# A change to a kernel

A Trainium2 kernel in Tile for eight cores. Each change is traced through the code before it is run; then its result is given, and at the end why.

## The inputs

From the reference program:

~~~python
D_MODEL = 1024
BATCH = 1
SEQ = 512
DEPTH = 1
D_MIX = D_MODEL
SSM_WIDTH = D_MIX // 4
POOL_WIDTH = D_MIX // 4
ATT_WIDTH = D_MIX // 2
N_PROJ = SSM_WIDTH + POOL_WIDTH + 3 * ATT_WIDTH
SSM_GROUP = 16
SSM_GROUPS = SSM_WIDTH // SSM_GROUP
SSM_STATE = 64
SSM_DT_MIN = 1e-3
SSM_DT_MAX = 1e-1
POOL_WINDOWS = (2, 4, 8, 16)
POOL_GROUP = POOL_WIDTH // len(POOL_WINDOWS)
ATT_HEAD_DIM = 64
ATT_HEADS = ATT_WIDTH // ATT_HEAD_DIM
MOBA_BLOCK = 256
MOBA_TOPK = 3
MOBA_Q_CHUNK = 32
REL_BUCKETS = 32
REL_MAX_DIST = 128
MOE_GROUPS = 4
MOE_EXPERTS_PER_GROUP = 4
MOE_EXPERTS = MOE_GROUPS * MOE_EXPERTS_PER_GROUP
MOE_TOPK = 2
D_EXPERT = D_MODEL // 4
RMS_EPS = 1e-6
NEG_INF = -1e30
kernel_name = 'hybrid_s5_pool_moba_hmoe'
~~~

The reference program's inputs, by name, type and shape, before any split over the cores:

~~~text
x: bfloat16 [1, 512, 1024]
rel_bias: bfloat16 [32, 8]
norm1_g: bfloat16 [1, 1024]
w_in: bfloat16 [1, 1024, 2048]
ssm_a_re: bfloat16 [1, 16, 64]
ssm_a_im: bfloat16 [1, 16, 64]
ssm_log_dt: bfloat16 [1, 16]
ssm_b_re: bfloat16 [1, 16, 64, 16]
ssm_b_im: bfloat16 [1, 16, 64, 16]
ssm_c_re: bfloat16 [1, 16, 16, 64]
ssm_c_im: bfloat16 [1, 16, 16, 64]
ssm_d: bfloat16 [1, 256]
ssm_glu_w: bfloat16 [1, 256, 256]
ssm_glu_b: bfloat16 [1, 256]
pool_w: bfloat16 [1, 4, 64, 64]
pool_b: bfloat16 [1, 256]
pool_scale: bfloat16 [1, 256]
w_out: bfloat16 [1, 1024, 1024]
norm2_g: bfloat16 [1, 1024]
moe_group_w: bfloat16 [1, 1024, 4]
moe_group_b: bfloat16 [1, 4]
moe_router_w: bfloat16 [1, 4, 1024, 4]
moe_router_b: bfloat16 [1, 4, 4]
moe_w_gate: bfloat16 [1, 16, 1024, 256]
moe_w_up: bfloat16 [1, 16, 1024, 256]
moe_w_down: bfloat16 [1, 16, 256, 1024]
final_norm_g: bfloat16 [1024]
~~~

## The kernel

This version passes the check below.

~~~python
import ml_dtypes
import numpy as np
import concourse.bass as bass
from concourse import mybir
ET = mybir.EngineType
F32 = mybir.dt.float32
F32R = mybir.dt.float32r
BF = mybir.dt.bfloat16
FP = mybir.dt.float16
A = mybir.AluOpType
AF = mybir.ActivationFunctionType
AX = mybir.AxisListType
CORES = ("core_a", "core_b", "hbm")
GROUPS = [list(range(8))]
SEQ, D = 512, 1024
ROUND = 12582912.0
NEG = -1e30
def input_shard_spec():
    return {
        "rel_bias": (None, CORES),
        "ssm_a_re": (None, CORES, None),
        "ssm_a_im": (None, CORES, None),
        "ssm_log_dt": (None, CORES),
        "ssm_b_re": (None, CORES, None, None),
        "ssm_b_im": (None, CORES, None, None),
        "ssm_c_re": (None, CORES, None, None),
        "ssm_c_im": (None, CORES, None, None),
        "ssm_d": (None, CORES),
        "moe_w_gate": (None, CORES, None, None),
        "moe_w_up": (None, CORES, None, None),
        "moe_w_down": (None, CORES, None, None),
    }
def _t5_bucket(n):
    n = np.maximum(n, 0)
    nf = np.maximum(n, 1).astype(np.float32)
    large = 16 + (np.log(nf / np.float32(16)) / np.float32(np.log(8.0)) * np.float32(16)).astype(np.int32)
    return np.where(n < 16, n, np.minimum(large, 31))
def _constants():
    ident = np.eye(128, dtype=np.float32)
    n = 511 - np.arange(640)
    onehot = np.zeros((33, 640), np.float32)
    onehot[_t5_bucket(n), np.arange(640)] = (n >= 0)
    onehot[32] = (n < 0)
    band = np.zeros((8, 128, 3, 128), np.float32)
    ti = np.arange(128)[:, None]
    to = np.arange(128)[None, :]
    for c in range(8):
        win = 2 ** (1 + c // 2)
        lagd = to - ti
        band[c, :, 0] = ((lagd >= 0) & (lagd < win)) / np.minimum(to + 1, win) - (lagd == 0)
        band[c, :, 1] = ((lagd >= 0) & (lagd < win)) / win - (lagd == 0)
        band[c, :, 2] = ((lagd + 128) < win) / win
    misc = np.zeros((128, 384), np.float32)
    misc[:, 0:128] = 1000.0 + np.arange(128) % 32
    p = np.arange(128)
    misc[:64, 128:256] = np.arange(64)[:, None] < (p % 64)[None, :]
    misc[:, 256:384] = (p % 64)[:, None] == (p % 64)[None, :]
    bf = ml_dtypes.bfloat16
    return dict(ident=ident, identb=ident.astype(bf), onehot=onehot.astype(bf), band=band.reshape(1024, 384), misc=misc,
                tidx=np.arange(SEQ, dtype=np.float32)[None])
def kernel(tc, ins, outs):
    nc = tc.nc
    V, S, T, G, Y = nc.vector, nc.scalar, nc.tensor, nc.gpsimd, nc.sync
    K = {k: nc.inline_tensor(v, name="cst_" + k) for k, v in _constants().items()}
    with tc.sbuf_pool(name="sb", bufs=1) as P, tc.psum_pool(name="ps", bufs=8) as PS, \
            tc.tile_pool(name="dr", bufs=1, space=bass.MemoryType.DRAM) as DR, \
            tc.manual_schedule(engines={ET.PE, ET.DVE, ET.Activation, ET.Pool}):
        def sb(shape, dt, name, tag=None):
            return P.tile(shape, dt, name=name, tag=tag or name)
        def ps(shape=(128, 512), dt=F32, name="bank"):
            return PS.tile(list(shape), dt, name=name, tag="bank")
        x_t = [sb([128, D], BF, f"x{i}") for i in range(4)]
        xr = ins["x"][0].rearrange("(i p) d -> i p d", p=128)
        w_in = sb([128, 8, 256], BF, "w_in")
        wsrc = ins["w_in"][0].rearrange("(c p) n -> p c n", p=128)
        ident = sb([128, 128], F32, "ident")
        g1r = sb([8, 128], BF, "g1r")
        wz = sb([128, 512], BF, "wz")
        V.memset(wz[:], 0.0)
        pid = Y.partition_id()
        rb = sb([32, 1], BF, "rb")
        onehot = sb([33, 640], BF, "onehot")
        identb = sb([128, 128], BF, "identb")
        S.dma_start(out=identb[:], in_=K["identb"][:])
        S.dma_start(out=g1r[:], in_=ins["norm1_g"][0].rearrange("(c p) -> c p", c=8))
        S.dma_start(out=x_t[1][:], in_=xr[1])
        Y.dma_start(out=x_t[0][:], in_=xr[0])
        pid = Y.partition_id()
        rb = sb([32, 1], BF, "rb")
        onehot = sb([33, 640], BF, "onehot")
        Y.dma_start(out=w_in[:, :, 0:64], in_=wsrc[:, :, bass.ds(pid * 64 + 512, 64)])
        Y.dma_start(out=w_in[:, :, 64:96], in_=wsrc[:, :, bass.ds(pid * 32, 32)])
        Y.dma_start(out=w_in[:, :, 96:128], in_=wsrc[:, :, bass.ds(pid * 32 + 256, 32)])
        Y.dma_start(out=w_in[:, :, 128:192], in_=wsrc[:, :, bass.ds(pid * 64 + 1024, 64)])
        Y.dma_start(out=w_in[:, :, 192:256], in_=wsrc[:, :, bass.ds(pid * 64 + 1536, 64)])
        Y.dma_start(out=x_t[2][:], in_=xr[2])
        Y.dma_start(out=x_t[3][:], in_=xr[3])
        Y.dma_start(out=ident[:], in_=K["ident"][:])
        vpid = V.partition_id()
        prm = sb([128, 3], BF, "prm")
        for g in range(2):
            G.dma_start(out=prm[64 * g:64 * g + 64, 2:3],
                        in_=ins["ssm_log_dt"][0:1, g:g + 1].broadcast_to([64, 1]))
        G.dma_start(out=prm[:, 0:1], in_=ins["ssm_a_re"][0].rearrange("g p -> (g p)").unsqueeze(1))
        G.dma_start(out=prm[:, 1:2], in_=ins["ssm_a_im"][0].rearrange("g p -> (g p)").unsqueeze(1))
        G.dma_start(out=rb[:], in_=ins["rel_bias"][:, :])
        G.dma_start(out=onehot[:], in_=K["onehot"][:])
        tidx = sb([128, SEQ], F32, "tidx")
        Y.dma_start(out=tidx[:], in_=K["tidx"][:].broadcast_to([128, SEQ]))
        rbl = sb([33, 128], BF, "rbl")
        G.memset(rbl[32:33, :], NEG)
        mhalf = sb([128, 4], F32, "mhalf")
        G.memset(mhalf[:], -0.5)
        bnat = sb([128, 2, 16], BF, "bnat")
        bn = [sb([128, 128], F32, f"bn{i}") for i in range(2)]
        cn = [sb([128, 128], BF, f"cn{i}") for i in range(2)]
        dvec = sb([128, 1], BF, "dvec")
        for t in (*bn, *cn, dvec):
            G.memset(t[:], 0.0)
        G.dma_start(out=bnat[:, 0, :], in_=ins["ssm_b_re"][0].rearrange("g p h -> (g p) h"))
        G.dma_start(out=bnat[:, 1, :], in_=ins["ssm_b_im"][0].rearrange("g p h -> (g p) h"))
        for i, nm in enumerate(("ssm_c_re", "ssm_c_im")):
            for g in range(2):
                G.dma_start(out=cn[i][64 + 16 * g:80 + 16 * g, 64 * g:64 * g + 64], in_=ins[nm][0, g])
        G.dma_start(out=dvec[64:96, :], in_=ins["ssm_d"][0].unsqueeze(1))
        band = sb([128, 3, 128], F32, "band")
        Y.dma_start(out=band[:].rearrange("p a b -> p (a b)"), in_=K["band"][bass.ds(pid * 128, 128), :])
        gluw = sb([128, 2, 256], BF, "gluw")
        poolw = sb([128, 2, 256], BF, "poolw")
        watt = sb([128, 6, D], BF, "watt")
        wpl = sb([128, 2, D], BF, "wpl")
        G.memset(poolw[:], 0.0)
        gsrc = ins["ssm_glu_w"][0].rearrange("(r q e) n -> q r e n", q=2, e=16)
        asrc = ins["w_out"][0, 512:1024, :].rearrange("(r q e) n -> q r e n", q=4, e=16)
        ssrc = ins["w_out"][0, 0:256, :].rearrange("(r q e) n -> q r e n", q=2, e=16)
        for q in range(4):
            Y.dma_start(out=watt[:, q], in_=asrc[q])
        for q in range(2):
            Y.dma_start(out=gluw[:, q], in_=gsrc[q])
        pwd = sb([128, 2, 64], BF, "pwd")
        psrc = ins["pool_w"][0].rearrange("g c d -> (g c) d").rearrange("(r q e) d -> q r e d", q=2, e=16)
        for q in range(2):
            Y.dma_start(out=pwd[:, q], in_=psrc[q])
        for q in range(2):
            Y.dma_start(out=watt[:, 4 + q], in_=ssrc[q])
        Y.dma_start(out=wpl[:], in_=ins["w_out"][0, 256:512, :].rearrange("(j p) n -> p j n", j=2))
        vp = sb([14, 128], BF, "vp")
        Y.dma_start(out=vp[0:8, :], in_=ins["norm2_g"][0].rearrange("(c p) -> c p", c=8))
        Y.dma_start(out=vp[8:10, :].rearrange("q (r e) -> q r e", e=16),
                    in_=ins["ssm_glu_b"][0].rearrange("(r q e) -> q r e", q=2, e=16))
        Y.dma_start(out=vp[10:12, :], in_=ins["pool_b"][0].rearrange("(j p) -> j p", j=2))
        Y.dma_start(out=vp[12:14, :], in_=ins["pool_scale"][0].rearrange("(j p) -> j p", j=2))
        rt = sb([40, 512], BF, "rt")
        Y.dma_start(out=rt[0:8, :], in_=ins["moe_group_w"][0].rearrange("(c p) g -> c (p g)", c=8))
        Y.dma_start(out=rt[8:40, :], in_=ins["moe_router_w"][0].rearrange("g (c p) e -> (g c) (p e)", c=8))
        rbn = sb([128, 20], BF, "rbn")
        Y.dma_start(out=rbn[:, 0:4], in_=ins["moe_group_b"][0:1, :].broadcast_to([128, 4]))
        Y.dma_start(out=rbn[:, 4:20], in_=ins["moe_router_b"].rearrange("o g e -> o (g e)").broadcast_to([128, 16]))
        misc = sb([128, 384], F32, "misc")
        Y.dma_start(out=misc[:], in_=K["misc"][:])
        g2n = sb([128, 512], BF, "g2n")
        gfn = sb([128, 512], BF, "gfn")
        for h in range(2):
            Y.dma_start(out=g2n[64 * h:64 * h + 64, :], in_=ins["norm2_g"][0:1, 512 * h:512 * h + 512].broadcast_to([64, 512]))
        wg = sb([128, 2, 8, 256], BF, "wg")
        wu = sb([128, 2, 8, 256], BF, "wu")
        wd = sb([128, 4, D], BF, "wd")
        for e in range(2):
            Y.dma_start(out=wg[:, e], in_=ins["moe_w_gate"][0, e].rearrange("(c p) f -> p c f", p=128))
            Y.dma_start(out=wu[:, e], in_=ins["moe_w_up"][0, e].rearrange("(c p) f -> p c f", p=128))
        Y.dma_start(out=wd[:], in_=ins["moe_w_down"][0].rearrange("e (k f) d -> f (e k) d", f=128))
        for h in range(2):
            Y.dma_start(out=gfn[64 * h:64 * h + 64, :], in_=ins["final_norm_g"][512 * h:512 * h + 512].unsqueeze(0).broadcast_to([64, 512]))
        identh = sb([128, 128], FP, "identh")
        onesf = sb([128, 128], F32, "onesf")
        onesb = sb([128, 128], BF, "onesb")
        G.memset(onesf[:], 1.0)
        G.tensor_copy(identh[:], ident[:])
        G.tensor_copy(onesb[:], onesf[:])
        xT = sb([128, 8, SEQ], BF, "xT")
        ss = sb([128, 4], F32, "ss")
        junk = sb([128, D], BF, "junk")
        g1f = sb([128, 8], F32, "g1f")
        t = ps()
        for _ in range(8):
            T.matmul(t[:], wz[:, 0:128], wz[:], start=True, stop=True)
        t = ps((128, 8), BF)
        T.transpose(t[:], g1r[:], identb[0:8, 0:8])
        V.tensor_copy(g1f[:], t[:])
        whi = sb([128, 8, 256], BF, "whi")
        wlo = sb([128, 8, 256], BF, "wlo")
        p1, p2 = ps(), ps()
        def warm(n):
            t = ps()
            for _ in range(n):
                T.matmul(t[:], wz[:, 0:128], wz[:], start=True, stop=True)
        def scale_hi(eng, h, c):
            cs = slice(128 * h, 128 * h + 128)
            if eng is S:
                S.mul(whi[:, c, cs], w_in[:, c, cs], g1f[:, c:c + 1])
            else:
                V.tensor_scalar(whi[:, c, cs], w_in[:, c, cs], g1f[:, c:c + 1], None, A.mult)
        def scale_lo(h, c):
            cs = slice(128 * h, 128 * h + 128)
            V.scalar_tensor_tensor(wlo[:, c, cs], w_in[:, c, cs], g1f[:, c:c + 1], whi[:, c, cs], A.mult, A.subtract)
        def flip(i):
            t = ps((128, 8, 128), BF)
            for c in range(8):
                T.transpose(t[:, c], x_t[i][:, 128 * c:128 * c + 128], identb[:])
            V.tensor_copy(xT[:, :, 128 * i:128 * i + 128], t[:])
        def proj(h, s, cr=range(8)):
            cs = slice(128 * h, 128 * h + 128)
            ts = slice(256 * s, 256 * s + 256)
            pp = (p1, p2)[h]
            for c in cr:
                T.matmul(pp[:, ts], whi[:, c, cs], xT[:, c, ts], start=(c == 0), stop=False)
                T.matmul(pp[:, ts], wlo[:, c, cs], xT[:, c, ts], start=False, stop=(c == 7))
        def square(i):
            S.activation(junk[:], x_t[i][:], AF.Square, accum_out=ss[:, i:i + 1])
        pf = sb([128, 24], F32, "pf")
        def col(i):
            return pf[:, i:i + 1]
        square(0)
        S.activation(col(2), prm[:, 2:3], AF.Exp)
        flip(0)
        warm(2)
        V.tensor_copy(rbl[0:32, :], rb[:].broadcast_to([32, 128]))
        V.tensor_copy(pf[:, 0:2], prm[:, 0:2])
        flip(1)
        square(1)
        for c in range(8):
            scale_hi(S, 0, c)
        V.tensor_scalar(col(3), col(0), col(2), None, A.mult)
        V.tensor_scalar(col(4), col(1), col(2), 1.0 / (2 * np.pi), A.mult, A.mult)
        S.activation(col(5), col(3), AF.Tanh, scale=0.5)
        frow = sb([128, 640], BF, "frow")
        fp1, fp2 = ps(), ps((128, 128))
        T.matmul(fp1[:], rbl[:], onehot[:, 0:512], start=True, stop=True)
        T.matmul(fp2[:], rbl[:], onehot[:, 512:640], start=True, stop=True)
        warm(2)
        S.copy(frow[:, 0:512], fp1[:])
        S.copy(frow[:, 512:640], fp2[:])
        scr = DR.tile([128, 640], BF, name="scr")
        G.dma_start(out=scr[:], in_=frow[:])
        toep = sb([128, 512], BF, "toep")
        sap = scr[:]
        G.dma_start(out=toep[:], in_=bass.AP(sap.tensor, sap.offset + 127, [[639, 128], [1, 512]]))
        for c in range(8):
            scale_lo(0, c)
        for c in range(8):
            scale_hi(S, 1, c)
        proj(0, 0)
        V.tensor_scalar(col(10), col(4), ROUND, ROUND, A.add, A.subtract)
        V.tensor_scalar(col(6), col(5), -1.0, 1.0, A.mult, A.add)
        for c in range(2):
            scale_lo(1, c)
        V.tensor_sub(col(11), col(4), col(10))
        V.reciprocal(col(7), col(6))
        for c in range(2, 5):
            scale_lo(1, c)
        flip(2)
        V.scalar_tensor_tensor(col(8), col(5), 2.0, col(7), A.mult, A.mult)
        for c in range(5, 8):
            scale_lo(1, c)
        flip(3)
        for i in (2, 3):
            square(i)
        proj(1, 0)
        V.tensor_scalar(col(9), col(8), 1.0, None, A.add)
        V.tensor_mul(col(17), col(0), col(0))
        lc = [sb([128, 128], BF, f"lc{i}") for i in range(3)]
        proj(0, 1)
        ph = sb([128, SEQ], F32, "ph")
        phk = sb([128, SEQ], F32, "phk")
        fr = [sb([128, SEQ], F32, f"fr{i}") for i in range(2)]
        cosT = sb([128, SEQ], BF, "cosT")
        sinT = sb([128, SEQ], BF, "sinT")
        V.tensor_scalar(ph[:], tidx[:], col(4), None, A.mult)
        V.tensor_scalar(ss[:], ss[:], 1.0 / D, 1e-6, A.mult, A.add)
        V.tensor_scalar(phk[:], ph[:], ROUND, ROUND, A.add, A.subtract)
        V.tensor_sub(fr[0][:], ph[:], phk[:])
        V.scalar_tensor_tensor(col(17), col(1), col(1), col(17), A.mult, A.add)
        TWO_PI = 6.2831850
        S.activation(col(12), col(11), AF.Sin, scale=TWO_PI)
        S.activation(col(13), col(11), AF.Sin, scale=TWO_PI / 2)
        S.activation(sinT[:], fr[0][:], AF.Sin, scale=TWO_PI)
        rstd = sb([128, 4], F32, "rstd")
        G.tensor_tensor(rstd[:], ss[:], mhalf[:], A.pow)
        dvf = sb([128, 1], F32, "dvf")
        G.tensor_copy(dvf[:], dvec[:])
        diagd = sb([128, 128], F32R, "diagd")
        G.tensor_scalar(diagd[:], ident[:], dvf[:, 0:1], None, A.mult)
        bandr = sb([128, 3, 128], F32R, "bandr")
        G.tensor_copy(bandr[:], band[:])
        ph2 = sb([128, SEQ], F32, "ph2")
        phk2 = sb([128, SEQ], F32, "phk2", tag="phk")
        V.tensor_scalar(ph2[:], fr[0][:], 0.25, None, A.add)
        V.reciprocal(col(18), col(17))
        V.tensor_scalar(phk2[:], ph2[:], ROUND, ROUND, A.add, A.subtract)
        V.scalar_tensor_tensor(col(14), col(13), 2.0, col(13), A.mult, A.mult)
        V.tensor_sub(fr[1][:], ph2[:], phk2[:])
        S.activation(cosT[:], fr[1][:], AF.Sin, scale=TWO_PI)
        S.activation(col(21), col(2), AF.Exp, scale=0.0)
        proj(1, 1, range(3))
        rb_ = ps()
        for i in range(4):
            T.matmul(rb_[:, 128 * i:128 * i + 128], rstd[:, i:i + 1].broadcast_to([128, 128]), ident[:], start=True, stop=True)
        rbc = sb([128, SEQ], F32, "rbc")
        S.copy(rbc[:], rb_[:])
        proj(1, 1, range(3, 8))
        V.tensor_mul(col(16), col(9), col(12))
        V.tensor_mul(col(15), col(14), col(9))
        V.tensor_sub(col(15), col(8), col(15))
        V.tensor_mul(col(19), col(16), col(1))
        V.tensor_mul(col(20), col(15), col(1))
        V.scalar_tensor_tensor(col(19), col(15), col(0), col(19), A.mult, A.add)
        V.scalar_tensor_tensor(col(20), col(16), col(0), col(20), A.mult, A.subtract)
        V.tensor_mul(col(19), col(19), col(18))
        V.tensor_mul(col(20), col(20), col(18))
        btmp = sb([128, 2, 16], F32, "btmp")
        V.tensor_scalar(btmp[:, 0], bnat[:, 1], col(20), None, A.mult)
        V.tensor_scalar(btmp[:, 1], bnat[:, 0], col(20), None, A.mult)
        for g in range(2):
            r = slice(64 * g, 64 * g + 64)
            c = slice(64 + 16 * g, 80 + 16 * g)
            V.scalar_tensor_tensor(bn[0][r, c], bnat[r, 0], pf[r, 19:20], btmp[r, 0], A.mult, A.subtract)
            V.scalar_tensor_tensor(bn[1][r, c], bnat[r, 1], pf[r, 19:20], btmp[r, 1], A.mult, A.add)
        lb = [sb([128, 128], F32R, f"lb{i}") for i in range(2)]
        for i in range(2):
            t = ps((128, 128))
            T.transpose(t[:], bn[i][:], ident[:])
            S.copy(lb[i][:], t[:])
        gq = sb([128, SEQ], F32R, "gq")
        V.tensor_mul(gq[:], p1[:], rbc[:])
        br, bi = ps(), ps()
        T.matmul(br[:], lb[0][:], gq[:], start=True, stop=True)
        T.matmul(bi[:], lb[1][:], gq[:], start=True, stop=True)
        bur = sb([128, SEQ], BF, "bur")
        bui = sb([128, SEQ], BF, "bui")
        S.copy(bur[:], br[:])
        S.copy(bui[:], bi[:])
        for i in range(2):
            t = ps((128, 128), BF)
            T.transpose(t[:], cn[i][:], identb[:])
            if i == 0:
                S.copy(lc[0][:], t[:])
            S.mul(lc[1 + i][:], t[:], -1.0)
        kv = sb([128, SEQ], F32R, "kv")
        V.scalar_tensor_tensor(kv[:], p2[:], 0.125, rbc[:], A.mult, A.mult)
        cat = sb([128, SEQ], FP, "cat")
        m = [sb([128, SEQ], BF, f"m{i}") for i in range(4)]
        wr = sb([128, SEQ], BF, "wr")
        wi = sb([128, SEQ], BF, "wi")
        zr = sb([128, SEQ], BF, "zr")
        zi = sb([128, SEQ], BF, "zi")
        m2 = [sb([128, SEQ], BF, f"n{i}") for i in range(4)]
        rbb = col(9).broadcast_to([128, SEQ])
        nm = sb([128, 4], F32, "nm")
        sm = sb([128, 4], F32, "sm")
        rs = sb([128, 4], F32, "rs")
        pT = sb([128, 4, SEQ], FP, "pT")
        pe = [sb([128, 512], FP, f"pe{i}") for i in range(4)]
        sps = {}
        def score(i):
            n = 128 * (i + 1)
            sps[i] = ps()
            T.matmul(sps[i][:, :n], identb[:], toep[:, 512 - n:], start=True, stop=False)
            T.matmul(sps[i][:, :n], gq[0:64, 128 * i:128 * i + 128], kv[0:64, :n], start=False, stop=True)
        def soft(i):
            n = 128 * (i + 1)
            V.reduce_max(nm[:, i:i + 1], sps[i][:, :n], AX.X, negate=True)
            S.activation(pe[i][:, :n], sps[i][:, :n], AF.Exp, bias=nm[:, i:i + 1], accum_out=sm[:, i:i + 1])
        def turn(i):
            V.reciprocal(rs[:, i:i + 1], sm[:, i:i + 1])
            t = ps((128, 4, 128), FP)
            for j in range(i + 1):
                T.transpose(t[:, j], pe[i][:, 128 * j:128 * j + 128], identh[:])
            S.copy(pT[:, :i + 1, 128 * i:128 * i + 128], t[:, :i + 1])
        av = sb([128, 4, 64], FP, "av")
        def mix(i):
            t = ps((128, 64))
            for j in range(i + 1):
                T.matmul(t[:], pT[:, j, 128 * i:128 * i + 128], vk[:, j], start=(j == 0), stop=(j == i))
            S.mul(av[:, i], t[:], rs[:, i:i + 1])
        def back(i):
            T.transpose(att[:, 128 * i:128 * i + 128], av[:, i], identh[:])
        plr = sb([128, SEQ], F32, "plr")
        S.copy(plr[96:128, :], p1[96:128, :])
        V.tensor_mul(m[0][:], bur[:], cosT[:])
        G.tensor_mul(m[3][:], bur[:], sinT[:])
        V.tensor_mul(m[1][:], bui[:], sinT[:])
        G.tensor_mul(m[2][:], bui[:], cosT[:])
        G.tensor_sub(wi[:], m[2][:], m[3][:])
        score(3)
        V.tensor_add(wr[:], m[0][:], m[1][:])
        score(2)
        soft(3)
        score(1)
        vkp = ps((128, 4, 64))
        for j in range(4):
            T.transpose(vkp[:, j], kv[64:128, 128 * j:128 * j + 128].bitcast(F32), ident[64:128, 64:128])
        score(0)
        soft(2)
        V.tensor_tensor_scan(zr[:], rbb, wr[:], 0.0, A.mult, A.add)
        turn(3)
        vk = sb([128, 4, 64], FP, "vk")
        soft(1)
        S.activation(vk[:], vkp[:], AF.Copy, scale=8.0)
        turn(2)
        V.tensor_tensor_scan(zi[:], rbb, wi[:], 0.0, A.mult, A.add)
        plp = ps((128, 4, 32))
        for j in range(4):
            T.transpose(plp[:, j], plr[96:128, 128 * j:128 * j + 128], ident[96:128, 96:128])
        plt = sb([128, 4, 32], F32R, "plt")
        mix(3)
        soft(0)
        turn(1)
        V.tensor_mul(m2[0][:], zr[:], cosT[:])
        G.tensor_mul(m2[3][:], zi[:], cosT[:])
        mix(2)
        turn(0)
        V.tensor_tensor(plt[:], plp[:], rstd[:].unsqueeze(2).broadcast_to([128, 4, 32]), A.mult)
        pp = ps()
        for j in range(4):
            o = pp[96:128, 128 * j:128 * j + 128]
            T.matmul(o, plt[:, j], bandr[:, 1 if j else 0], start=True, stop=(j == 0))
            if j:
                T.matmul(o, plt[:, j - 1], bandr[:, 2], start=False, stop=True)
        yp_ = ps()
        T.matmul(yp_[:], diagd[:], gq[:], start=True, stop=False)
        V.tensor_mul(m2[2][:], zr[:], sinT[:])
        T.matmul(yp_[:], lc[0][:], m2[0][:], start=False, stop=False)
        mix(1)
        att = ps((64, 512), FP)
        back(3)
        mix(0)
        back(2)
        V.tensor_mul(m2[1][:], zi[:], sinT[:])
        back(1)
        back(0)
        S.copy(cat[96:128, :], pp[96:128, :])
        V.tensor_copy(cat[0:64, :], att[:])
        T.matmul(yp_[:], lc[2][:], m2[2][:], start=False, stop=False)
        T.matmul(yp_[:], lc[1][:], m2[1][:], start=False, stop=False)
        T.matmul(yp_[:], lc[2][:], m2[3][:], start=False, stop=True)
        S.copy(cat[64:96, :], yp_[64:96, :])
        for g in range(4):
            G.tensor_copy(poolw[32 * g:32 * g + 32, :, 64 * g:64 * g + 64], pwd[32 * g:32 * g + 32])
        gwp = sb([128, 2, 2, 8, 16], BF, "gwp")
        for q in range(2):
            G.tensor_copy(gwp[:, q], gluw[:, q].rearrange("p (r q e) -> p q r e", q=2, e=16))
        ub = sb([64, 128], BF, "ub")
        G.tensor_copy(ub[:], misc[0:64, 128:256])
        rc = sb([128, 8, 64], FP, "rc")
        with tc.collective(replica_groups=GROUPS, shared_outs=[rc[:]], sems=1) as cc:
            cc.remote_dma_broadcast_einops(rc[:], cat[:], remote_sem=cc.sems[0], sizes=dict(e=16, t=64),
                                           rearrange="R (q e) (S t) -> S (R e) q t")
            cc.wait_inc(cc.sems[0], 16, acquire=[rc[:]])
        t = ps((128, 14), BF)
        T.transpose(t[:], vp[:], identb[0:14, 0:14])
        vt = sb([128, 14], F32, "vt")
        V.tensor_copy(vt[:], t[:])
        hb = sb([128, 2], F32, "hb")
        V.tensor_scalar(hb[:], vt[:, 8:10], 0.5, None, A.mult)
        t = ps((128, 20, 8), BF)
        rtv = rt[:].rearrange("k (p e) -> k e p", e=4)
        for e in range(4):
            T.transpose(t[:, 5 * e:5 * e + 5].rearrange("p b c -> p (b c)"), rtv[:, e], identb[0:40, 0:40])
        rwg = sb([128, 20, 8], F32, "rwg")
        V.tensor_tensor(rwg[:], t[:], vt[:, 0:8].unsqueeze(1).broadcast_to([128, 20, 8]), A.mult)
        rbias = sb([128, 4, 5], F32, "rbias")
        V.tensor_copy(rbias[:, :, 0], rbn[:, 0:4])
        V.tensor_copy(rbias[:, :, 1:5], rbn[:, 4:20].rearrange("p (g e) -> p e g", e=4))
        xown = sb([128, 8, 64], BF, "xown")
        V.tensor_copy(xown[:], xT[:, :, bass.ds(vpid * 64, 64)])
        ysm = rc[:, 4:6, :]
        gy = sb([128, 2, 64], F32, "gy")
        V.tensor_mul(gy[:], ysm, ysm)
        V.tensor_scalar(gy[:], gy[:], 0.044715, 1.0, A.mult, A.add)
        V.tensor_mul(gy[:], gy[:], ysm)
        S.activation(gy[:], gy[:], AF.Tanh, scale=0.7978845608028654)
        yg = sb([128, 2, 64], FP, "yg")
        yq = sb([128, 2, 64], F32, "yq")
        V.tensor_scalar(yq[:], ysm, 0.25, None, A.mult)
        V.scalar_tensor_tensor(yg[:], gy[:], 1.0, yq[:], A.add, A.mult)
        pq = ps((128, 2, 64))
        for j in range(2):
            for q in range(2):
                T.matmul(pq[:, j], poolw[:, q, 128 * j:128 * j + 128], rc[:, 6 + q], start=(q == 0), stop=(q == 1))
        ypl = sb([128, 2, 64], FP, "ypl")
        for j in range(2):
            V.tensor_scalar(ypl[:, j], pq[:, j], vt[:, 10 + j:11 + j], vt[:, 12 + j:13 + j], A.add, A.mult)
        zp = ps((128, 2, 64))
        for j in range(2):
            for q in range(2):
                T.matmul(zp[:, j], gwp[:, q, j].rearrange("p r e -> p (r e)"), yg[:, q], start=(q == 0), stop=(q == 1))
        th = sb([128, 2, 64], F32, "th")
        yss = sb([128, 2, 64], FP, "yss")
        for j in range(2):
            S.activation(th[:, j], zp[:, j], AF.Tanh, bias=hb[:, j:j + 1], scale=1.0)
        V.scalar_tensor_tensor(yss[:], th[:], 1.0, yg[:], A.add, A.mult)
        xa = [ps((128, 4, 64)) for _ in range(2)]
        for c in range(8):
            o = xa[c // 4][:, c % 4]
            ds = slice(128 * c, 128 * c + 128)
            if c % 4 == 0:
                T.matmul(xa[c // 4][:], identb[:], xown[:, c:c + 4], start=True, stop=False)
            for q in range(4):
                T.matmul(o, watt[:, q, ds], rc[:, q], start=False, stop=False)
            for j in range(2):
                T.matmul(o, wpl[:, j, ds], ypl[:, j], start=False, stop=False)
        x1 = sb([128, 8, 64], F32, "x1")
        x1b = sb([128, 8, 64], BF, "x1b")
        sq = sb([128, 8, 64], BF, "sq")
        for h in range(2):
            for c in range(4 * h, 4 * h + 4):
                for j in range(2):
                    T.matmul(xa[h][:, c % 4], watt[:, 4 + j, 128 * c:128 * c + 128], yss[:, j], start=False, stop=(j == 1 and c % 4 == 3))
            hs = slice(4 * h, 4 * h + 4)
            V.tensor_copy(x1[:, hs], xa[h][:])
            S.copy(x1b[:, hs], x1[:, hs])
            V.tensor_mul(sq[:, hs], x1[:, hs], x1[:, hs])
        lT = ps((20, 64))
        for c in range(8):
            T.matmul(lT[:], rwg[:, :, c], x1[:, c], start=(c == 0), stop=(c == 7))
        s2 = ps((128, 2))
        for h in range(2):
            for c in range(8):
                T.matmul(s2[64 * h:64 * h + 64], sq[:, c], onesb[:, 0:2], start=(c == 0), stop=(c == 7))
        lTs = sb([20, 2, 64], F32, "lTs")
        V.tensor_copy(lTs[:], lT[:].unsqueeze(1).broadcast_to([20, 2, 64]))
        xp = ps((128, 512), BF)
        for c in range(8):
            h, m_ = c // 4, c % 4
            T.transpose(xp[64 * h:64 * h + 64, 128 * m_:128 * m_ + 128], x1b[:, c], identb[:])
        lp = ps((128, 4, 5))
        T.transpose(lp[:].rearrange("p a b -> p (a b)"), lTs[:].rearrange("k a t -> k (a t)"), ident[0:20, 0:20])
        q = sb([128, 16], F32, "q")
        def qc(i):
            return q[:, i:i + 1]
        V.tensor_scalar(qc(0), s2[:, 0:1], 1.0 / D, 1e-6, A.mult, A.add)
        G.tensor_tensor(qc(1), qc(0), mhalf[:, 0:1], A.pow)
        X1R = sb([128, 512], F32, "X1R")
        S.copy(X1R[:], xp[:])
        xg2 = sb([128, 512], F32, "xg2")
        V.tensor_mul(xg2[:], X1R[:], g2n[:])
        lg = sb([128, 4, 5], F32, "lg")
        V.scalar_tensor_tensor(lg[:], lp[:], qc(1), rbias[:], A.mult, A.add)
        V.reduce_max(qc(2), lg[:, :, 0], AX.X)
        og = sb([128, 4], BF, "og")
        V.tensor_scalar(og[:], lg[:, :, 0], qc(2), None, A.is_equal)
        rk = ps((128, 4))
        T.matmul(rk[:], ub[:], og[0:64, :], start=True, stop=True)
        h2r = sb([128, 512], BF, "h2r")
        V.tensor_scalar(h2r[:], xg2[:], qc(1), None, A.mult)
        rm = sb([128, 4], F32, "rm")
        V.scalar_tensor_tensor(rm[:], og[:], 1000.0, rk[:], A.mult, A.add)
        iota = misc[:, 0:128].rearrange("p (g s) -> p g s", g=4)
        wcb = sb([64, 4], BF, "wcb")
        def dispatch(rnd):
            Pm = sb([128, 4, 32], BF, f"Pm{rnd}")
            if rnd:
                V.tensor_scalar(rm[:], rm[:], -32.0, None, A.add)
            V.tensor_tensor(Pm[:], rm[:].unsqueeze(2).broadcast_to([128, 4, 32]), iota, A.is_equal)
            hsend = sb([128, 4, 2, 8, 32], BF, f"hsend{rnd}", tag="hsend")
            hin = sb([128, 8, 8, 32], BF, f"hin{rnd}", tag="hin")
            Pd = sb([64, 2, 4, 2, 16], BF, f"Pd{rnd}")
            for i in range(2):
                G.tensor_copy(Pd[:, :, :, i], Pm[0:64].rearrange("p g (h s) -> p h g s", h=2))
            hv = hsend[:].rearrange("p g i c s -> p i c g s")
            for h in range(2):
                hp = ps((128, 4, 128))
                for k in range(4):
                    T.matmul(hp[:, k], h2r[64 * h:64 * h + 64, 128 * k:128 * k + 128],
                             Pm[64 * h:64 * h + 64].rearrange("p g s -> p (g s)"), start=True, stop=True)
                hpv = hp[:].rearrange("p c (g s) -> p c g s", g=4)
                (S.copy if h else V.tensor_copy)(hv[:, 0, 4 * h:4 * h + 4], hpv)
                V.tensor_copy(hsend[:, :, 1, 4 * h:4 * h + 4], hsend[:, :, 0, 4 * h:4 * h + 4])
            with tc.collective(replica_groups=GROUPS, shared_outs=[hin[:]], sems=1) as cc:
                cc.remote_dma_broadcast_einops(hin[:].rearrange("p r c s -> p r (c s)"), hsend[:].rearrange("p g i c s -> p (g i) (c s)"),
                                               remote_sem=cc.sems[0], rearrange="R p S f -> S p R f")
                cc.wait_inc(cc.sems[0], 16, acquire=[hin[:]])
            return Pm, Pd, hin
        def combine(rnd, Pm, Pd):
            cp = ps((128, 4, 128))
            for e in range(4):
                T.matmul(cp[:, e], wcb[:, e:e + 1].broadcast_to([64, 128]), Pm[0:64].rearrange("p g s -> p (g s)"), start=True, stop=True)
            csd = sb([128, 4, 2, 66], BF, f"csd{rnd}")
            cin = sb([128, 8, 66], BF, f"cin{rnd}")
            cpv = cp[:].rearrange("p (i e) (g s) -> p i g e s", i=2, g=4)
            for i in range(2):
                (S.copy if i else V.tensor_copy)(csd[:, :, i, 0:64].rearrange("p g (e s) -> p g e s", e=2), cpv[:, i])
            V.tensor_copy(csd[:, :, :, 64:66], mxc[:].unsqueeze(2).unsqueeze(3).broadcast_to([128, 4, 2, 2]))
            with tc.collective(replica_groups=GROUPS, shared_outs=[cin[:]], sems=1) as cc:
                cc.remote_dma_broadcast_einops(cin[:], csd[:].rearrange("p g i f -> p (g i) f"),
                                               remote_sem=cc.sems[0], rearrange="R p S f -> S p R f")
                cc.wait_inc(cc.sems[0], 16, acquire=[cin[:]])
            pb = ps((128, 2, 64))
            for hs in range(2):
                T.matmul(pb[:, hs], Pd[:, hs].rearrange("p g i s -> p (g i s)"), identb[0:64, 0:64], start=True, stop=True)
            Pb = sb([128, 2, 64], BF, f"Pb{rnd}")
            S.copy(Pb[:], pb[:])
            return Pb, cin
        def experts(rnd, hin, cin):
            act = sb([128, 4, 2, 8, 16], BF, f"act{rnd}", tag="act")
            for e in range(2):
                for k in range(2):
                    gu = ps((128, 2, 8, 32))
                    fs = slice(128 * k, 128 * k + 128)
                    for w_, wt in enumerate((wg, wu)):
                        for c in range(8):
                            T.matmul(gu[:, w_], wt[:, e, c, fs], hin[:, :, c, :], start=(c == 0), stop=(c == 7))
                    tt = sb([128, 8, 32], BF, f"tt{e}{k}")
                    S.activation(tt[:], gu[:, 0], AF.Tanh, scale=0.5)
                    V.scalar_tensor_tensor(tt[:], tt[:], 1.0, gu[:, 0], A.add, A.mult)
                    V.tensor_mul(tt[:], tt[:], gu[:, 1])
                    V.tensor_mul(act[:, 2 * e + k].rearrange("p h r s -> p r h s"), tt[:].rearrange("p r (h s) -> p r h s", h=2),
                                 cin[:, :, 32 * e:32 * e + 32].rearrange("p r (h s) -> p r h s", h=2))
            yb = sb([128, 2, D], BF, f"yb{rnd}", tag="yb")
            YR = sb([128, 2, D], BF, f"YR{rnd}")
            with tc.collective(replica_groups=GROUPS, shared_outs=[YR[:]], sems=4) as cc:
                for hs in range(2):
                    for dh in range(2):
                        yo = ps()
                        for k in range(4):
                            T.matmul(yo[:], act[:, k, hs].rearrange("p r s -> p (r s)"), wd[:, k, 512 * dh:512 * dh + 512], start=(k == 0), stop=(k == 3))
                        (S.copy if dh else V.tensor_copy)(yb[:, hs, 512 * dh:512 * dh + 512], yo[:])
                        dsl = slice(512 * dh, 512 * dh + 512)
                        cc.remote_dma_broadcast_einops(YR[:, hs, dsl], yb[:, hs, dsl], remote_sem=cc.sems[2 * hs + dh], sizes=dict(s=16),
                                                       rearrange="R (S s) d -> S (R s) d")
                for hs in range(2):
                    for dh in range(2):
                        cc.wait_inc(cc.sems[2 * hs + dh], 16, acquire=[YR[:, hs, 512 * dh:512 * dh + 512]])
            return YR
        def scatter(Pb, YR):
            xo = ps()
            for hs in range(2):
                for h in range(2):
                    T.matmul(xo[64 * h:64 * h + 64, :], Pb[:, hs], YR[:, hs, 512 * h:512 * h + 512], start=(hs == 0), stop=(hs == 1))
            return xo
        Pm, Pd, hin = dispatch(0)
        V.tensor_scalar(qc(3), qc(2), -1.0, None, A.mult)
        eg = sb([128, 4], F32, "eg")
        S.activation(eg[:], lg[:, :, 0], AF.Exp, bias=qc(3), accum_out=qc(4))
        V.reciprocal(qc(5), qc(4))
        em = sb([128, 4, 4], F32, "em")
        V.tensor_tensor(em[:], lg[:, :, 1:5], og[:].unsqueeze(1).broadcast_to([128, 4, 4]), A.mult)
        es = sb([128, 4], F32, "es")
        V.reduce_sum(es[:], em[:], AX.X)
        V.reduce_max(qc(6), es[:], AX.X)
        o1 = sb([128, 4], F32, "o1")
        V.tensor_scalar(o1[:], es[:], qc(6), None, A.is_equal)
        e2 = sb([128, 4], F32, "e2")
        V.scalar_tensor_tensor(e2[:], o1[:], -3e38, es[:], A.mult, A.add)
        V.reduce_max(qc(7), e2[:], AX.X)
        o2 = sb([128, 4], F32, "o2")
        V.tensor_scalar(o2[:], e2[:], qc(7), None, A.is_equal)
        V.tensor_sub(qc(8), qc(7), qc(6))
        S.activation(qc(9), qc(8), AF.Exp)
        V.tensor_scalar(qc(10), qc(9), 1.0, None, A.add)
        V.reciprocal(qc(11), qc(10))
        V.scalar_tensor_tensor(qc(12), qc(11), 0.5, qc(5), A.mult, A.mult)
        V.tensor_mul(qc(13), qc(12), qc(9))
        V.tensor_scalar(o1[:], o1[:], qc(12), None, A.mult)
        V.scalar_tensor_tensor(wcb[:], o2[0:64], q[0:64, 13:14], o1[0:64], A.mult, A.add)
        mc = ps((128, 4))
        T.matmul(mc[:], onesb[0:64], og[0:64, :], start=True, stop=True)
        mxc = sb([128, 1], F32, "mxc")
        V.reduce_max(mxc[:], mc[:], AX.X)
        Pb, cin = combine(0, Pm, Pd)
        fl = sb([1, 1], F32, "fl")
        fi = sb([1, 1], mybir.dt.int32, "fi")
        V.reduce_max(fl[:], cin[0:1, :, 64], AX.X)
        V.tensor_scalar(fi[:], fl[:], 32.0, None, A.is_gt)
        YR = experts(0, hin, cin)
        flag = nc.values_load(fi[:], min_val=0, max_val=1)
        with tc.If(flag):
            Pm2, Pd2, hin2 = dispatch(1)
            Pb2, cin2 = combine(1, Pm2, Pd2)
            YR2 = experts(1, hin2, cin2)
            xo2 = scatter(Pb2, YR2)
            V.tensor_add(X1R[:], xo2[:], X1R[:])
        xo = scatter(Pb, YR)
        x2 = sb([128, 512], F32, "x2")
        V.tensor_add(x2[:], xo[:], X1R[:])
        sj = sb([128, 512], BF, "sj")
        qf = sb([128, 4], F32, "qf")
        S.activation(sj[:], x2[:], AF.Square, accum_out=qf[:, 0:1])
        xg = sb([128, 512], F32, "xg")
        V.tensor_mul(xg[:], x2[:], gfn[:])
        t = ps((128, 1))
        T.matmul(t[:], misc[:, 256:384], qf[:, 0:1], start=True, stop=True)
        V.tensor_scalar(qf[:, 1:2], t[:], 1.0 / D, 1e-6, A.mult, A.add)
        G.tensor_tensor(qf[:, 2:3], qf[:, 1:2], mhalf[:, 0:1], A.pow)
        om = sb([128, 512], BF, "om")
        V.tensor_scalar(om[:], xg[:], qf[:, 2:3], None, A.mult)
        oall = sb([128, 8, 512], BF, "oall")
        with tc.collective(replica_groups=GROUPS, shared_outs=[oall[:]], sems=1) as cc:
            cc.remote_dma_broadcast_einops(oall[:], om[:], remote_sem=cc.sems[0], repeat="R p d -> S p R d")
            cc.wait_inc(cc.sems[0], 16, acquire=[oall[:]])
        ov = outs[0][0].rearrange("(r t) d -> t r d", r=8)
        Y.dma_start(out=ov[:, :, 0:512], in_=oall[0:64])
        S.dma_start(out=ov[:, :, 512:1024], in_=oall[64:128])
~~~

## The check

Each version is built for the chip and then run in the instruction-level simulator with its race detector on. The run must end, and the outputs must be finite and agree with the reference within bounds. A version can fail by a data race, a semaphore race, a deadlock, NaN or inf, wrong values, a read of memory that it has not written, or a refusal by the build. The simulator fills memory that was never written with NaN and refuses most reads of bytes that still belong to an earlier tile. Tile gives a tile its slot at its first write; tiles of one tag take their slots in the order in which the code first writes them, while other ready work may be reordered; a deadlock over slots is found when the kernel is built.

## Change 1, to the kernel above

~~~diff
--- before.py
+++ after.py
@@ -2,6 +2,8 @@
 import numpy as np
 import concourse.bass as bass
 from concourse import mybir
+from concourse.kernels.custom_comms.operand import get_peer_info
+from concourse.libnrt import PhysicalAddress, logical_to_physical_core_id
 ET = mybir.EngineType
 F32 = mybir.dt.float32
 F32R = mybir.dt.float32r
@@ -490,6 +492,15 @@
         ypl = sb([128, 2, 64], FP, "ypl")
         for j in range(2):
             V.tensor_scalar(ypl[:, j], pq[:, j], vt[:, 10 + j:11 + j], vt[:, 12 + j:13 + j], A.add, A.mult)
+        xa = [ps((128, 4, 64)) for _ in range(2)]
+        def attpart(h, cr):
+            for c in cr:
+                for q in range(4):
+                    T.matmul(xa[h][:, c], watt[:, q, 512 * h + 128 * c:512 * h + 128 * c + 128], rc[:, q], start=False, stop=False)
+        for h in range(2):
+            T.matmul(xa[h][:], identb[:], xown[:, 4 * h:4 * h + 4], start=True, stop=False)
+        attpart(0, range(4))
+        attpart(1, range(2))
         zp = ps((128, 2, 64))
         for j in range(2):
             for q in range(2):
@@ -499,27 +510,23 @@
         for j in range(2):
             S.activation(th[:, j], zp[:, j], AF.Tanh, bias=hb[:, j:j + 1], scale=1.0)
         V.scalar_tensor_tensor(yss[:], th[:], 1.0, yg[:], A.add, A.mult)
-        xa = [ps((128, 4, 64)) for _ in range(2)]
+        attpart(1, range(2, 4))
         for c in range(8):
-            o = xa[c // 4][:, c % 4]
-            ds = slice(128 * c, 128 * c + 128)
-            if c % 4 == 0:
-                T.matmul(xa[c // 4][:], identb[:], xown[:, c:c + 4], start=True, stop=False)
-            for q in range(4):
-                T.matmul(o, watt[:, q, ds], rc[:, q], start=False, stop=False)
             for j in range(2):
-                T.matmul(o, wpl[:, j, ds], ypl[:, j], start=False, stop=False)
+                T.matmul(xa[c // 4][:, c % 4], wpl[:, j, 128 * c:128 * c + 128], ypl[:, j], start=False, stop=False)
         x1 = sb([128, 8, 64], F32, "x1")
         x1b = sb([128, 8, 64], BF, "x1b")
         sq = sb([128, 8, 64], BF, "sq")
         for h in range(2):
-            for c in range(4 * h, 4 * h + 4):
+            for c in range(4):
                 for j in range(2):
-                    T.matmul(xa[h][:, c % 4], watt[:, 4 + j, 128 * c:128 * c + 128], yss[:, j], start=False, stop=(j == 1 and c % 4 == 3))
-            hs = slice(4 * h, 4 * h + 4)
-            V.tensor_copy(x1[:, hs], xa[h][:])
-            S.copy(x1b[:, hs], x1[:, hs])
-            V.tensor_mul(sq[:, hs], x1[:, hs], x1[:, hs])
+                    T.matmul(xa[h][:, c], watt[:, 4 + j, 512 * h + 128 * c:512 * h + 128 * c + 128], yss[:, j], start=False, stop=(j == 1 and c == 3))
+        V.tensor_copy(x1[:, 0:4], xa[0][:])
+        V.tensor_copy(x1[:, 4:8], xa[1][:])
+        S.activation(sq[:, 0:4], x1[:, 0:4], AF.Square)
+        V.tensor_mul(sq[:, 4:8], x1[:, 4:8], x1[:, 4:8])
+        S.copy(x1b[:, 0:4], x1[:, 0:4])
+        S.copy(x1b[:, 4:8], x1[:, 4:8])
         lT = ps((20, 64))
         for c in range(8):
             T.matmul(lT[:], rwg[:, :, c], x1[:, c], start=(c == 0), stop=(c == 7))
@@ -540,10 +547,9 @@
             return q[:, i:i + 1]
         V.tensor_scalar(qc(0), s2[:, 0:1], 1.0 / D, 1e-6, A.mult, A.add)
         G.tensor_tensor(qc(1), qc(0), mhalf[:, 0:1], A.pow)
-        X1R = sb([128, 512], F32, "X1R")
-        S.copy(X1R[:], xp[:])
         xg2 = sb([128, 512], F32, "xg2")
-        V.tensor_mul(xg2[:], X1R[:], g2n[:])
+        V.tensor_mul(xg2[:], xp[:], g2n[:])
+        X1R = sb([128, 512], BF, "X1R")
         lg = sb([128, 4, 5], F32, "lg")
         V.scalar_tensor_tensor(lg[:], lp[:], qc(1), rbias[:], A.mult, A.add)
         V.reduce_max(qc(2), lg[:, :, 0], AX.X)
@@ -552,7 +558,8 @@
         rk = ps((128, 4))
         T.matmul(rk[:], ub[:], og[0:64, :], start=True, stop=True)
         h2r = sb([128, 512], BF, "h2r")
-        V.tensor_scalar(h2r[:], xg2[:], qc(1), None, A.mult)
+        S.mul(h2r[:], xg2[:], qc(1))
+        S.copy(X1R[:], xp[:])
         rm = sb([128, 4], F32, "rm")
         V.scalar_tensor_tensor(rm[:], og[:], 1000.0, rk[:], A.mult, A.add)
         iota = misc[:, 0:128].rearrange("p (g s) -> p g s", g=4)
@@ -595,50 +602,73 @@
                 cc.remote_dma_broadcast_einops(cin[:], csd[:].rearrange("p g i f -> p (g i) f"),
                                                remote_sem=cc.sems[0], rearrange="R p S f -> S p R f")
                 cc.wait_inc(cc.sems[0], 16, acquire=[cin[:]])
+            return cin
+        def back_select(rnd, Pd):
             pb = ps((128, 2, 64))
             for hs in range(2):
                 T.matmul(pb[:, hs], Pd[:, hs].rearrange("p g i s -> p (g i s)"), identb[0:64, 0:64], start=True, stop=True)
             Pb = sb([128, 2, 64], BF, f"Pb{rnd}")
             S.copy(Pb[:], pb[:])
-            return Pb, cin
-        def experts(rnd, hin, cin):
+            return Pb
+        def experts(rnd, hin, mid):
             act = sb([128, 4, 2, 8, 16], BF, f"act{rnd}", tag="act")
+            tts = []
+            def weigh(i, cin):
+                e = i // 2
+                V.tensor_mul(act[:, i].rearrange("p h r s -> p r h s"), tts[i][:].rearrange("p r (h s) -> p r h s", h=2),
+                             cin[:, :, 32 * e:32 * e + 32].rearrange("p r (h s) -> p r h s", h=2))
             for e in range(2):
                 for k in range(2):
-                    gu = ps((128, 2, 8, 32))
+                    gu = [ps((128, 8, 32)) for _ in range(2)]
                     fs = slice(128 * k, 128 * k + 128)
                     for w_, wt in enumerate((wg, wu)):
                         for c in range(8):
-                            T.matmul(gu[:, w_], wt[:, e, c, fs], hin[:, :, c, :], start=(c == 0), stop=(c == 7))
+                            T.matmul(gu[w_][:], wt[:, e, c, fs], hin[:, :, c, :], start=(c == 0), stop=(c == 7))
                     tt = sb([128, 8, 32], BF, f"tt{e}{k}")
-                    S.activation(tt[:], gu[:, 0], AF.Tanh, scale=0.5)
-                    V.scalar_tensor_tensor(tt[:], tt[:], 1.0, gu[:, 0], A.add, A.mult)
-                    V.tensor_mul(tt[:], tt[:], gu[:, 1])
-                    V.tensor_mul(act[:, 2 * e + k].rearrange("p h r s -> p r h s"), tt[:].rearrange("p r (h s) -> p r h s", h=2),
-                                 cin[:, :, 32 * e:32 * e + 32].rearrange("p r (h s) -> p r h s", h=2))
+                    tts.append(tt)
+                    S.activation(tt[:], gu[0][:], AF.Tanh, scale=0.5)
+                    V.scalar_tensor_tensor(tt[:], tt[:], 1.0, gu[0][:], A.add, A.mult)
+                    V.tensor_mul(tt[:], tt[:], gu[1][:])
+                    if e == 0 and k == 0:
+                        Pb, cin = mid()
+                    else:
+                        if e == 0:
+                            weigh(0, cin)
+                        weigh(2 * e + k, cin)
             yb = sb([128, 2, D], BF, f"yb{rnd}", tag="yb")
             YR = sb([128, 2, D], BF, f"YR{rnd}")
             with tc.collective(replica_groups=GROUPS, shared_outs=[YR[:]], sems=4) as cc:
-                for hs in range(2):
-                    for dh in range(2):
-                        yo = ps()
-                        for k in range(4):
-                            T.matmul(yo[:], act[:, k, hs].rearrange("p r s -> p (r s)"), wd[:, k, 512 * dh:512 * dh + 512], start=(k == 0), stop=(k == 3))
-                        (S.copy if dh else V.tensor_copy)(yb[:, hs, 512 * dh:512 * dh + 512], yo[:])
-                        dsl = slice(512 * dh, 512 * dh + 512)
-                        cc.remote_dma_broadcast_einops(YR[:, hs, dsl], yb[:, hs, dsl], remote_sem=cc.sems[2 * hs + dh], sizes=dict(s=16),
-                                                       rearrange="R (S s) d -> S (R s) d")
+                yo = {}
+                def down(i, ks):
+                    hs, dh = i // 2, i % 2
+                    if i not in yo:
+                        yo[i] = ps()
+                    for k in ks:
+                        T.matmul(yo[i][:], act[:, k, hs].rearrange("p r s -> p (r s)"), wd[:, k, 512 * dh:512 * dh + 512],
+                                 start=(k == 0), stop=(k == 3))
+                down(0, range(3))
+                down(1, range(3))
+                for i in range(4):
+                    hs, dh = i // 2, i % 2
+                    down(i, range(4) if hs else (3,))
+                    dsl = slice(512 * dh, 512 * dh + 512)
+                    (S.copy if dh else V.tensor_copy)(yb[:, hs, dsl], yo[i][:])
+                    cc.remote_dma_broadcast_einops(YR[:, hs, dsl], yb[:, hs, dsl], remote_sem=cc.sems[i], sizes=dict(s=16),
+                                                   rearrange="R (S s) d -> S (R s) d")
                 for hs in range(2):
                     for dh in range(2):
                         cc.wait_inc(cc.sems[2 * hs + dh], 16, acquire=[YR[:, hs, 512 * dh:512 * dh + 512]])
-            return YR
-        def scatter(Pb, YR):
+            return Pb, cin, YR
+        def scatter(Pb, YR, res):
             xo = ps()
+            if res is not None:
+                T.matmul(xo[:], identb[:], res[:], start=True, stop=False)
             for hs in range(2):
                 for h in range(2):
-                    T.matmul(xo[64 * h:64 * h + 64, :], Pb[:, hs], YR[:, hs, 512 * h:512 * h + 512], start=(hs == 0), stop=(hs == 1))
+                    T.matmul(xo[64 * h:64 * h + 64, :], Pb[:, hs], YR[:, hs, 512 * h:512 * h + 512], start=(hs == 0 and res is None), stop=(hs == 1))
             return xo
         Pm, Pd, hin = dispatch(0)
+        warm(7)
         V.tensor_scalar(qc(3), qc(2), -1.0, None, A.mult)
         eg = sb([128, 4], F32, "eg")
         S.activation(eg[:], lg[:, :, 0], AF.Exp, bias=qc(3), accum_out=qc(4))
@@ -667,37 +697,45 @@
         T.matmul(mc[:], onesb[0:64], og[0:64, :], start=True, stop=True)
         mxc = sb([128, 1], F32, "mxc")
         V.reduce_max(mxc[:], mc[:], AX.X)
-        Pb, cin = combine(0, Pm, Pd)
         fl = sb([1, 1], F32, "fl")
         fi = sb([1, 1], mybir.dt.int32, "fi")
-        V.reduce_max(fl[:], cin[0:1, :, 64], AX.X)
-        V.tensor_scalar(fi[:], fl[:], 32.0, None, A.is_gt)
-        YR = experts(0, hin, cin)
+        def mid():
+            cin = combine(0, Pm, Pd)
+            Pb = back_select(0, Pd)
+            V.reduce_max(fl[:], cin[0:1, :, 64], AX.X)
+            V.tensor_scalar(fi[:], fl[:], 32.0, None, A.is_gt)
+            return Pb, cin
+        Pb, cin, YR = experts(0, hin, mid)
         flag = nc.values_load(fi[:], min_val=0, max_val=1)
         with tc.If(flag):
             Pm2, Pd2, hin2 = dispatch(1)
-            Pb2, cin2 = combine(1, Pm2, Pd2)
-            YR2 = experts(1, hin2, cin2)
-            xo2 = scatter(Pb2, YR2)
+            Pb2, cin2, YR2 = experts(1, hin2, lambda: (back_select(1, Pd2), combine(1, Pm2, Pd2)))
+            xo2 = scatter(Pb2, YR2, None)
             V.tensor_add(X1R[:], xo2[:], X1R[:])
-        xo = scatter(Pb, YR)
-        x2 = sb([128, 512], F32, "x2")
-        V.tensor_add(x2[:], xo[:], X1R[:])
+        xo = scatter(Pb, YR, X1R)
         sj = sb([128, 512], BF, "sj")
         qf = sb([128, 4], F32, "qf")
-        S.activation(sj[:], x2[:], AF.Square, accum_out=qf[:, 0:1])
-        xg = sb([128, 512], F32, "xg")
-        V.tensor_mul(xg[:], x2[:], gfn[:])
+        S.activation(sj[:], xo[:], AF.Square, accum_out=qf[:, 0:1])
         t = ps((128, 1))
         T.matmul(t[:], misc[:, 256:384], qf[:, 0:1], start=True, stop=True)
         V.tensor_scalar(qf[:, 1:2], t[:], 1.0 / D, 1e-6, A.mult, A.add)
-        G.tensor_tensor(qf[:, 2:3], qf[:, 1:2], mhalf[:, 0:1], A.pow)
+        xg = sb([128, 512], F32, "xg")
+        V.tensor_mul(xg[:], xo[:], gfn[:])
         om = sb([128, 512], BF, "om")
-        V.tensor_scalar(om[:], xg[:], qf[:, 2:3], None, A.mult)
         oall = sb([128, 8, 512], BF, "oall")
         with tc.collective(replica_groups=GROUPS, shared_outs=[oall[:]], sems=1) as cc:
-            cc.remote_dma_broadcast_einops(oall[:], om[:], remote_sem=cc.sems[0], repeat="R p d -> S p R d")
-            cc.wait_inc(cc.sems[0], 16, acquire=[oall[:]])
+            G.tensor_tensor(qf[:, 2:3], qf[:, 1:2], mhalf[:, 0:1], A.pow)
+            V.tensor_scalar(om[:], xg[:], qf[:, 2:3], None, A.mult)
+            for arm in tc.SwitchCoreId([ET.Pool], n=512):
+                r = arm.logical % 8
+                base = arm.logical - r
+                cores = [PhysicalAddress.from_phys(logical_to_physical_core_id(base + i, arm.node_id_4), node_id=arm.node_id_4)
+                         for i in range(8)]
+                to = get_peer_info(cores[r], cores[0])
+                cc.remote_dma(oall[:, r], om[:], remote_sem=cc.sems[0], pid=to.peer_pid, routing_id=to.peer_routing_id, dma_engine_mask=to.peer_dma_mask)
+                if r == 0:
+                    total = sum(bin(get_peer_info(c, cores[0]).peer_dma_mask).count("1") for c in cores)
+                    cc.wait_inc(cc.sems[0], total, acquire=[oall[:]])
         ov = outs[0][0].rearrange("(r t) d -> t r d", r=8)
         Y.dma_start(out=ov[:, :, 0:512], in_=oall[0:64])
         S.dma_start(out=ov[:, :, 512:1024], in_=oall[64:128])
~~~

### Trace

1. Hunks in order.
 - Two imports.
 - `xa` is allocated earlier, before `zp`, and filled through `attpart`; the `wpl` and `yss` matmuls are re-indexed.
 - `x1`, `sq` and `x1b` are evacuated in a new order.
 - `X1R` becomes BF; `xg2` reads `xp` directly; `h2r` moves to S.
 - `combine` loses its `pb` part to `back_select`.
 - `experts` takes `mid`, splits `gu` into two banks, delays weighting and splits the down matmuls.
 - `scatter` gains a residual matmul; `warm(7)` is added.
 - The tail reads `xo` instead of `x2`.
 - The last collective becomes `remote_dma` to `cores[0]` inside `tc.SwitchCoreId`.

2. `xa`: does any matmul accumulate before its bits are set? For h=0 and h=1 the identity matmul writes `xa[h][:]` (256 fp32 columns) with `start=True`, before `attpart(0, range(4))` and `attpart(1, range(2))`. The Trainium skill's PSUM page says `first_mm` clears the bank's bits and sets those it writes, so later `start=False` matmuls add. Coverage: half 0 has c=0..3; half 1 has c=0,1 and then 2,3. Column index `512*h+128*c` gives 0, 128, ..., 896, as before. The `wpl` loop has c=0..7 at `xa[c // 4][:, c % 4]`. The last `yss` product has `stop` at j=1, c=3, once per half. `zp` is another tile, so its `start` clears another bank. The sum is the same.

3. Slots there: `pq`, two `xa` and `zp` are four banks live of eight. `lT`, `s2`, `xp`, `lp` and `rk` follow, after `pq` and `zp` have had their readers. `xp` now lives until `S.copy(X1R[:], xp[:])`, which follows `S.mul(h2r...)`, which needs `qc(1)` from G, which needs only `s2`. No later bank is needed for that chain.

4. `x1`: V writes both halves, then S squares half 0, V squares half 1 and S copies both into `x1b`. All eight columns of `sq` and `x1b` are written before `s2` and the transposes read them.

5. `V.tensor_mul(xg2[:], xp[:], g2n[:])`: one PSUM input, one SBUF input, which VectorE allows; a bf16 read of PSUM is legal. S also reads `xp`; Tile serializes two engines on one bank. Does the BF `X1R` lose anything? `xp` already held bf16 `x1b`, so the copy is exact; only the conditional add rounds again.

6. `experts(0, hin, mid)`, first trip e=0, k=0: two `gu` banks get eight matmuls each, `tt00` is formed, then `mid()` runs. Its inputs: `wcb`, `mxc`, `Pm` and `Pd` are all written above the call. `fl` and `fi` are allocated above it, and `fi` is written inside it, before `values_load`. Trip e=0, k=1: `weigh(0, cin)` then `weigh(1, cin)`. Trip e=1, k=0: `weigh(2)`; last: `weigh(3)`. All of `act[:, 0..3]` is written. The tags `tt00`, `tt01`, `tt10` and `tt11` are distinct, so holding `tt00` past `mid` blocks nothing in the round.

7. Can the moved combine exchange block between cores? PE must finish the first `gu` pair, which waits for `hin`, which needs only peers' dispatch sends. These precede everything in `experts`. No peer waits on a combine before its dispatch, so there is no cycle. In round 1, `(back_select(1, Pd2), combine(1, Pm2, Pd2))` evaluates left to right and returns Pb, cin in the unpacked order.

8. Down matmuls: `down(0, range(3))` and `down(1, range(3))` use two banks, with `start` at k=0. Then i=0 and i=1 add k=3 with `stop`; i=2 and i=3 run k=0..3. Each bank holds one group. Semaphore index i equals the former `2 * hs + dh`, and the waits of 16 are unchanged.

9. `scatter(Pb, YR, X1R)`: the identity matmul starts all 128 partitions × 512 columns, 2 KiB, one bank. Then `start=(hs == 0 and res is None)` is False for all four, so each half accumulates twice onto the residual. With `None`, the two halves are partitions 0–63 and 64–127, different quadrants, as the earlier code had it. `identb` and `X1R` are both BF.

10. Tail: S reads `xo` with an accumulator; V reads `xo` and `gfn` after it. `qf[:, 0:1]` feeds the matmul into `t`; column 1 then column 2 are written before `om`. The G power works on SBUF only. `warm(7)` fills a bank nobody reads and uses the zeroed `wz`.

11. The final exchange. Each core takes its arm: r=0 sends `om` to `oall[:, 0]` of `cores[0]`, r=3 to `oall[:, 3]`, r=7 to `oall[:, 7]`. Core 0 receives all eight slices and waits for `total`, the sum of engine bits in the senders' masks. Is that the count of increments? The earlier broadcasts from eight senders wait for 16, which fits two engines per sender; each sender's mask here is the one summed, so count and wait agree by construction, provided each engine increments once. The wait asks for the full sum, so no subset can meet it.

12. What do cores 1 to 7 hold? Nothing sends to their `oall`, and they skip `wait_inc`. Yet `Y.dma_start(out=ov[:, :, 0:512], in_=oall[0:64])` runs on them too. They copy unwritten SBUF, which the simulator fills with NaN, into their own `outs[0]`. The tag `oall` is used once, so the bytes belong to no earlier tile; nor does any send race with those reads. Whether these seven copies count as the result is decided by the harness, which is not printed; no output shard is declared, so every core has a full output, and one copy suffices as the answer. On core 0 the copy is complete.

13. Is core 0's read of `oall` ordered? `acquire=[oall[:]]` is on the Pool arm for r=0, and the two output DMAs follow the collective that lists `oall` in `shared_outs`. `om` is written by V inside the collective, before the switch. How the builder tracks the arms is not in the printed lines.

14. Weighing: the compute rearrangements close. The riskiest access is the output copy from `oall`: on core 0 `cc.wait_inc(cc.sems[0], total, acquire=[oall[:]])` closes it; on the other cores it carries NaN into outputs that a gather to core 0 treats as unused. The forecast is a pass, with NaN in outputs as the main alternative if every core's copy is compared.

Verdict before the run: it passes the check (chance of passing: 62 in 100).

### Result

The version read memory that it had not written, or went out of bounds.

~~~text
concourse.bass_interp.WorkerFailure: Worker process crashed during simulation: 2 (exit code 1), 3 (exit code 1), 4 (exit code 1), 5 (exit code 1), 6 (exit code 1), 7 (exit code 1), 8 (exit code 1)
Worker 2 raised RuntimeError: Attempt to read data for sbuf tensor oall_1244 (id: 169) accessed memory that's uninitialized
(The other workers' errors are in this exception's `raised`, and on stderr.)
~~~

## Why change 1 failed

Another version passed the same check. Against the failing version:

~~~diff
--- before.py
+++ after.py
@@ -723,7 +723,7 @@
         V.tensor_mul(xg[:], xo[:], gfn[:])
         om = sb([128, 512], BF, "om")
         oall = sb([128, 8, 512], BF, "oall")
-        with tc.collective(replica_groups=GROUPS, shared_outs=[oall[:]], sems=1) as cc:
+        with tc.collective(replica_groups=GROUPS, shared_outs=[oall[:]], sems=4) as cc:
             G.tensor_tensor(qf[:, 2:3], qf[:, 1:2], mhalf[:, 0:1], A.pow)
             V.tensor_scalar(om[:], xg[:], qf[:, 2:3], None, A.mult)
             for arm in tc.SwitchCoreId([ET.Pool], n=512):
@@ -732,10 +732,17 @@
                 cores = [PhysicalAddress.from_phys(logical_to_physical_core_id(base + i, arm.node_id_4), node_id=arm.node_id_4)
                          for i in range(8)]
                 to = get_peer_info(cores[r], cores[0])
-                cc.remote_dma(oall[:, r], om[:], remote_sem=cc.sems[0], pid=to.peer_pid, routing_id=to.peer_routing_id, dma_engine_mask=to.peer_dma_mask)
+                total = sum(bin(get_peer_info(c, cores[0]).peer_dma_mask).count("1") for c in cores)
+                for i in range(4):
+                    pr = slice(32 * i, 32 * i + 32)
+                    cc.remote_dma(oall[pr, r], om[pr], remote_sem=cc.sems[i], pid=to.peer_pid, routing_id=to.peer_routing_id,
+                                  dma_engine_mask=to.peer_dma_mask)
                 if r == 0:
-                    total = sum(bin(get_peer_info(c, cores[0]).peer_dma_mask).count("1") for c in cores)
-                    cc.wait_inc(cc.sems[0], total, acquire=[oall[:]])
+                    for i in range(4):
+                        cc.wait_inc(cc.sems[i], total, acquire=[oall[32 * i:32 * i + 32]])
         ov = outs[0][0].rearrange("(r t) d -> t r d", r=8)
-        Y.dma_start(out=ov[:, :, 0:512], in_=oall[0:64])
-        S.dma_start(out=ov[:, :, 512:1024], in_=oall[64:128])
+        with tc.If(pid == 0):
+            for i in range(4):
+                t0 = 32 * i % 64
+                h = 32 * i // 64
+                Y.dma_start(out=ov[t0:t0 + 32, :, 512 * h:512 * h + 512], in_=oall[32 * i:32 * i + 32])
~~~

The last collective used to be `cc.remote_dma_broadcast_einops(oall[:], om[:], ...)`, which pushed every core's `om` to all eight cores. That protected the same output lines in the passing kernel: every `oall` was fully written. After the change every arm sends with `get_peer_info(cores[r], cores[0])`, so only core 0 receives slices `oall[:, 0]` to `oall[:, 7]`.

`Y.dma_start(out=ov[:, :, 0:512], in_=oall[0:64])` and the matching `S.dma_start` stayed outside any test of the core. `cc.wait_inc` stands only under `if r == 0:` and merely declares a count; the join pads the other arms, so nothing stops the reads on the seven others. They read bytes nobody wrote. The message names `oall_1244` in worker 2, and seven workers, 2 to 8, fail; that these are cores 1 to 7 is likely.

The deciding rule, from the check and the message, is that a DMA's read of unwritten SBUF fails at once.

In the repair, `with tc.If(pid == 0):` removes the reads, a real cure. The four row slices and four semaphores are not needed for it.

On a chip the seven cores would store stale SBUF bytes in their `outs[0]`. Whether that harms the answer depends on whether `outs[0]` is private to a core, which is not printed; not run.

The trace in hindsight. Step 12 reached the fault and let it go. It says the seven cores "copy unwritten SBUF, which the simulator fills with NaN", then sets the point aside with "Whether these seven copies count as the result is decided by the harness". That assumes the fault shows only when an output is compared. The printed check lists "a read of memory that it has not written" as a failure by itself, so the DMA fails at its read on those cores, whatever becomes of `ov`.

Step 14 repeats the error: it names NaN in outputs as the main alternative, and its "gather to core 0" is printed nowhere. Reading the output DMAs against the check's list would have given the failure that was reported, a read of memory that was not written.

Step 12's remark that the other cores "skip `wait_inc`" is true of the source, but does not show that they pass without waiting by themselves: the join pads them. Step 11's match of sum and wait holds for core 0 and has no part in the fault. The trace named no separate second fault.

To carry over. When an all-core broadcast is narrowed to one receiver, check every later read of the destination on the cores that no longer receive; here the unwritten read is itself the failure, even if its result is never used.
